# A change to a kernel

A Trainium2 kernel in raw Bass. Each change is traced through the code before it is run; then its result is given, and at the end why.

## The inputs

From the reference program:

~~~python
D_MODEL = 1024
BATCH = 1
SEQ = 1024
DEPTH = 1
DEC_BATCH = 1
DEC_SEQ = 512
PAST_LEN = 128
D_MIX = D_MODEL
HEAD_DIM = 64
CONV_W = 3 * D_MIX // 8
FOURIER_W = D_MIX // 4
SGU_W = D_MIX - CONV_W - FOURIER_W
CONV_HEADS = CONV_W // HEAD_DIM
FOURIER_GROUPS = FOURIER_W // HEAD_DIM
SGU_HEADS = SGU_W // HEAD_DIM
CONV_K = 3
CHUNK = 128
IN_W = 3 * CONV_W + FOURIER_W + 2 * SGU_W
SPLITS = (CONV_W, 2 * CONV_W, 3 * CONV_W, 3 * CONV_W + FOURIER_W, 3 * CONV_W + FOURIER_W + SGU_W)
N_EXPERTS = 16
CAPACITY_FACTOR = 2
D_EXPERT = D_MODEL
N_MOD = 6
EPS = 1e-6
kernel_name = 'hybrid_parallel_conv_fourier_sgu_ec_moe_encoder'
_drawn_inputs = setup_inputs
def setup_inputs(seed: int = 0) -> dict:
    key = jax.random.key(seed)
    ks = jax.random.split(key, 24)
    nrm = jax.random.normal
    f32 = jnp.float32
    return {
        'x_prompt': nrm(ks[0], (BATCH, SEQ, D_MODEL), f32),
        'x_sample': nrm(ks[1], (DEC_BATCH, DEC_SEQ, D_MODEL), f32),
        'c_prompt': nrm(ks[2], (BATCH, D_MODEL), f32),
        'c_sample': nrm(ks[3], (DEC_BATCH, D_MODEL), f32),
        'w_ada': nrm(ks[4], (DEPTH, D_MODEL, N_MOD * D_MODEL), f32) * (0.5 * D_MODEL ** -0.5),
        'b_ada': nrm(ks[5], (DEPTH, N_MOD * D_MODEL), f32) * 0.02,
        'g_mix': 1.0 + 0.02 * nrm(ks[6], (DEPTH, D_MODEL), f32),
        'w_in': nrm(ks[7], (DEPTH, D_MODEL, IN_W), f32) * D_MODEL ** -0.5,
        'conv_w': nrm(ks[8], (DEPTH, CONV_K, CONV_W), f32) * CONV_K ** -0.5,
        'g_sgu': 1.0 + 0.02 * nrm(ks[9], (DEPTH, SGU_W), f32),
        'w_spatial': nrm(ks[10], (DEPTH, SGU_HEADS, CHUNK, CHUNK), f32) * CHUNK ** -0.5,
        'b_spatial': 1.0 + 0.02 * nrm(ks[11], (DEPTH, SGU_HEADS, CHUNK), f32),
        'g_grp': 1.0 + 0.02 * nrm(ks[12], (DEPTH, D_MIX), f32),
        'w_out': nrm(ks[13], (DEPTH, D_MIX, D_MODEL), f32) * D_MIX ** -0.5,
        'g_ffn': 1.0 + 0.02 * nrm(ks[14], (DEPTH, D_MODEL), f32),
        'w_router': nrm(ks[15], (DEPTH, D_MODEL, N_EXPERTS), f32) * D_MODEL ** -0.5,
        'w_gate': nrm(ks[16], (DEPTH, N_EXPERTS, D_MODEL, D_EXPERT), f32) * D_MODEL ** -0.5,
        'w_up': nrm(ks[17], (DEPTH, N_EXPERTS, D_MODEL, D_EXPERT), f32) * D_MODEL ** -0.5,
        'w_down': nrm(ks[18], (DEPTH, N_EXPERTS, D_EXPERT, D_MODEL), f32) * D_EXPERT ** -0.5,
        'g_final': 1.0 + 0.02 * nrm(ks[19], (D_MODEL,), f32),
    }
def setup_inputs(seed=0):
    import zlib
    import numpy as np
    out = dict(_drawn_inputs(seed))
    spreads = {}
    factors = {'g_mix': 5.952,
     'g_sgu': 8.0,
     'b_spatial': 8.0,
     'g_grp': 8.0,
     'g_ffn': 8.0,
     'g_final': 2.829}
    for name, (base, spread) in spreads.items():
        noise = np.random.default_rng([zlib.crc32(name.encode()), seed]).standard_normal(out[name].shape)
        drawn = base * np.exp(spread * noise) if base else spread * noise
        out[name] = __import__('jax').numpy.asarray(drawn.astype(out[name].dtype))
    for name, factor in factors.items():
        out[name] = (out[name] * factor).astype(out[name].dtype)
    return out
~~~

## The kernel

This version passes the check below. Parts that the changes do not touch are left out, as marked.

~~~python
import numpy as np
import concourse.bass as bass
from concourse import mybir
P = 128
D = 1024
KB = D // P
W = (1024, 512)
BASE = (0, W[0])
TOK = sum(W)
NT = TOK // P
GT = 4
GW = GT * P
# ... lines 13 to 21 left out
NE = 16
CAP_P, CAP_S = 2 * W[0] // NE, 2 * W[1] // NE
CAP = CAP_P + CAP_S
CAPS = (CAP_P, CAP_S)
# ... lines 26 to 28 left out
CW = 256
N_CH = 12
RAW = 4
SPL = 6
# ... lines 33 to 43 left out
BLOCKS = (range(0, 3), range(3, 5), range(5, 8))
SPLIT_ORDER = [b for k in NORMS for b in BLOCKS[k]]
ROUTER = {2: (("tokens", 5), ("blocks", 6)), 3: (("logits", 6),), 4: (("tokens", 6), ("blocks", 7)), 5: (("logits", 7),),
# ... lines 47 to 51 left out
def z_steps(s):
    order = ["zf0", "zf1", "zv0", "ab0", "zv1", "vt0", "zv2", "vt1", "zu0", "vt2", "zu1", "zu2", "zc0", "sv0", "za0", "zb0",
             "zc1", "za1", "ssq2", "zb1", "zc2", "za2", "zb2"]
    out, blocks, ada = [], 0, 0
    for name in order:
        step = (name[:-1], int(name[-1]))
        out.append(step)
        if step[0] in COL:
            blocks += 1
            for _ in range(2 if s == 0 and blocks >= len(FIRST) else 0):
# ... lines 62 to 81 left out
def bank_events():
# ... lines 83 to 116 left out
    for s in range(2):
        for n, (kind, i) in enumerate(z_steps(s)):
# ... lines 119 to 141 left out
            for what, t in ROUTER.get(n, ()) if s else ():
                if what == "tokens":
                    job("lt", 0, t)
                if what == "blocks":
# ... lines 146 to 172 left out
                    job("ssq", s, 0)
            if t == 0:
                job("ssq", s, 1)
            if t >= 2 and (s, t) != (1, TL[1] - 1):
                job("lg", s, t - 2)
        if s == 0:
            x_blocks(1, 0, 0, 4)
            for kind, i in FIRST:
                opened(kind, 1, i, 0)
            x_blocks(1, 0, 4, KB)
            for kind, i in FIRST:
                filled(kind, 1, i, 0)
    job("lt", 1, 1)
    job("lg", 1, 2)
    job("lt", 1, 2)
    router_blocks(1, 3)
    job("lg", 1, 3)
    job("lt", 1, 3)
    for g in range(NG[1]):
        job("aff", 1, g)
    for k in range(GT):
        opened("xe", k)
    opened("warm")
    job("idx", 1)
    return events
def drainer_of(key):
    name = key[0]
    if name in ("adam", "mod", "ada"):
        return "dve_mod"
    if name == "ssq":
        return "dve_sums"
    if name == "h2T" and key[1] and key[2] in (TL[1] - 3, TL[1] - 2):
        return "act"
    if name in ("hT", "h2T"):
        return "act" if key[3] % 2 == 0 else "dve"
    if name == "ab":
        return "dve" if key[3] else "act"
    if name == "out":
        return "act" if key[3] == NORMS[0] and key[1:3] != (1, TL[1] - 1) else "dve"
    return "act" if name in ("zc", "zf", "zu", "zv", "vt", "lg", "even") else "dve"
ADA_HALF = {("adam", 0): 0, ("mod", 0): 1, ("adam", 1): 0, ("mod", 1): 1, ("ada", 0): 0, ("ada", 1): 1, ("ada", 2): 0,
            ("ada", 3): 1}
def bank_plan(events):
    home, before, user, now_open, left = {}, {}, {}, set(), {b: -1 for b in range(8)}
    last_ada = max(n for n, (what, key) in enumerate(events) if key in ADA_HALF)
    for n, (what, key) in enumerate(events):
# ... lines 219 to 221 left out
        elif key[0] == "xe":
# ... lines 223 to 235 left out
def dft_constants():
# ... lines 237 to 241 left out
        both = np.stack([np.cos(ang), -np.sin(ang)], 3) / np.sqrt(s * HD)
# ... lines 243 to 248 left out
    return {"dft_0": seq(W[0]), "dft_1": seq(W[1]), "dft_head": head.astype(np.float32),
            "ident": np.eye(P, dtype=np.float32)}
def encoder_kernel(nc, a, y_p, y_s):
    K = 1024
# ... lines 253 to 301 left out
    raw = at("raw", 0, [RAW, KB * CW])
    xe = at("xe", 32 * K, [2, D])
    xT = at("xT", 40 * K, [KB, 2 * CAP], F32R)
    hid = at("hid", 52 * K, [FB, 2 * CAP], F32R)
    whi = at("whi", 64 * K, [SPL, KB * CW], F32R)
    wlo = at("wlo", 112 * K, [SPL, KB * CW], F32R)
    gu_l = at("gu_l", 160 * K, [2, 2, CAP])
    gu = at("gu", 163 * K, [2, 2, CAP])
    sg = at("sg", 166 * K, [2, CAP])
    hidf = at("hidf", 167.5 * K, [2, CAP])
# ... lines 312 to 326 left out
    ident = small("ident_sb", [P])
# ... lines 328 to 358 left out
    ps = nc.alloc_psum_tensor("ps", [P, 8, GW], F32)
# ... lines 360 to 370 left out
    home, before = bank_plan(events)
# ... lines 372 to 384 left out
    def bank(*key):
        return ps[:, home[key], :]
    def ada_bank(*key):
        return bank(*key)[:, AW * ADA_HALF[key]:AW * (ADA_HALF[key] + 1)]
# ... lines 389 to 432 left out
    xe_in, scattered, late_rounds = sems("xe_in", "scattered", "late_rounds")
# ... lines 434 to 444 left out
    w_hi, w_split = sems("w_hi", "w_split")
    t_filled, t_hi, t_lo = sems("t_filled", "t_hi", "t_lo")
    gu_filled, lo_copied, gu_summed = sems("gu_filled", "lo_copied", "gu_summed")
    silu_done, hid_done, hid_hi, hid_lo = sems("silu_done", "hid_done", "hid_hi", "hid_lo")
    d_used, ysl_copied, ye_sum, ye_ready, ye_free = sems("d_used", "ysl_copied", "ye_sum", "ye_ready", "ye_free")
    gate_cur, idx_cur, first_rows, prompt_in, prompt_hi, prompt_lo = sems(
        "gate_cur", "idx_cur", "first_rows", "prompt_in", "prompt_hi", "prompt_lo")
    ssf_ready, var_f, std_f, rsf_ready, fin_ready = sems("ssf_ready", "var_f", "std_f", "rsf_ready", "fin_ready")
    accg_in, rows_sum, ssr_ready, var_r, std_r, rows_ready, rows_out, root_set = sems(
        "accg_in", "rows_sum", "ssr_ready", "var_r", "std_r", "rows_ready", "rows_out", "root_set")
    x_of = (a["x_prompt"][0], a["x_sample"][0])
    seq_of = [0] * TL[0] + [1] * TL[1]
    def x_rows(tt):
        s = seq_of[tt]
        return x_of[s][P * (tt - T0[s]):P * (tt - T0[s] + 1), :]
    def out_rows(tt):
        s = seq_of[tt]
        return (y_p, y_s)[s][0, P * (tt - T0[s]):P * (tt - T0[s] + 1), :]
    w_in, w_ada, w_out = a["w_in"][0], a["w_ada"][0], a["w_out"][0]
    w_g = a["w_gate"][0].rearrange("e (k p) f -> e p k f", p=P)
    w_u = a["w_up"][0].rearrange("e (k p) f -> e p k f", p=P)
    w_d = a["w_down"][0].rearrange("e (k p) f -> e p k f", p=P)
    def first_of(k, first, end):
        return ps[:, k, 0:2 * CAP].rearrange("p (a n) -> p a n", a=2)[:, :, first:end]
    def load_chunk(eng, e, j):
        slot = raw[:, j % RAW, :]
        if j < 8:
            src = (w_g, w_u)[j % 2][e, :, :, CW * (j // 2):CW * (j // 2 + 1)]
            dst = slot.rearrange("p (k f) -> p k f", k=KB)
        else:
            src = w_d[e, :, 2 * (j - 8):2 * (j - 8) + 2, :]
            dst = slot.rearrange("p (k f) -> p k f", k=2)
        eng.dma_start(dst, src).then_inc(raw_in[j % RAW], 16)
    with nc.Block() as block:
        @block.sync
        def _(sp):
            for name, at_row, n in (("c_prompt", V_C, 8), ("c_sample", V_C + 8, 8), ("g_mix", V_GMIX, 8),
                                    ("g_grp", V_GGRP, 8), ("g_sgu", V_GSGU, 3)):
                sp.dma_start(rows[at_row:at_row + n, :], a[name].rearrange("a (b n) -> (a b) n", n=P)
                             ).then_inc(rows_in, 16)
            sp.dma_start(rows[V_CONV:V_CONV + 9, :], a["conv_w"].rearrange("a k (b n) -> (a k b) n", n=P)
                         ).then_inc(rows_in, 16)
            def load_stream(n):
                c = stream[n]
# ... lines 489 to 572 left out
            with sp.Fori(0, NE - 1) as e:
                for j in range(N_CH):
                    sp.wait_ge(w_split, e * N_CH + (j + 1))
# ... lines 576 to 580 left out
            for j in range(N_CH - RAW):
                sp.wait_ge(w_split, (NE - 1) * N_CH + j + 1)
# ... lines 583 to 586 left out
            sp.wait_ge(t_filled, NE * 4)
            for tt in range(NT):
                if 2 <= tt < 10 and tt % 2 == 0:
                    sp.wait_ge(w_split, (NE - 1) * N_CH + 8 + tt // 2)
# ... lines 591 to 599 left out
        def _(pool):
# ... lines 601 to 623 left out
            def gather(e, copies):
# ... lines 625 to 628 left out
                pool.indirect_dma_start(xe[:, 0, :], None, h2_d, bass.IndirectOffsetOnAxis(ap=icur[:, 0:1], axis=0)
                                        ).then_inc(xe_in, 16)
                pool.indirect_dma_start(xe[:, 1, 0:D // 2], None, h2_half,
# ... lines 632 to 636 left out
                pool.wait_ge(ye_ready, e * 3 + 3)
                pool.sem_inc(pool_tick, 1)
                pool.indirect_dma_start(acc_d, bass.IndirectOffsetOnAxis(ap=iscat[:, 0:1], axis=0), ye[:, 0, :],
                                        None, compute_op=ALU.add).then_inc(scattered, 16)
                pool.indirect_dma_start(acc_d, bass.IndirectOffsetOnAxis(ap=iscat[0:CAP_S, 1:2], axis=0),
                                        ye[0:CAP_S, 1, :], None, compute_op=ALU.add).then_inc(scattered, 16)
                pool.wait_ge(scattered, e * 32 + 32)
                pool.nop().then_inc(ye_free, 1)
            pool.wait_ge(routed, 3)
            wait_filled(pool, "out", 1, TL[1] - 1, 1, 1)
            for i in range(GT):
                pool.wait_ge(h2_out[i], 16 * TL[0] // GT)
            pool.tensor_copy(icur[:, 0:1], rowg[:, 0, 0:1]).then_inc(idx_cur, 1)
            pool.wait_ge(idx_cur, 1)
            pool.indirect_dma_start(xe[:, 0, :], None, h2_d[0:W[0], :],
                                    bass.IndirectOffsetOnAxis(ap=icur[:, 0:1], axis=0)).then_inc(xe_in, 16)
            for i in range(2):
                pool.wait_ge(x2_out[i], 16 * NT // 2)
# ... lines 655 to 660 stand in the diff
            pool.wait_ge(routed, 7)
            with pool.Fori(0, NE - 1) as e:
                pool.wait_ge(t_filled, e * 4 + 4)
                gather(e + 1, e * 2 + 2)
                scatter(e, e * 2 + 3)
            pool.tensor_copy(iscat[:, :], rowid[:, :, NE - 1:NE].rearrange("p a b -> p (a b)")).then_inc(idx_cur, 1)
            pool.wait_ge(gu_filled, NE * FB)
            pool.wait_ge(idx_cur, NE * 2)
            pool.indirect_dma_start(accg[:, 0, :], None, acc_d, bass.IndirectOffsetOnAxis(ap=iscat[:, 0:1], axis=0)
                                    ).then_inc(accg_in, 16)
            pool.indirect_dma_start(accg[0:CAP_S, 1, :], None, acc_d,
                                    bass.IndirectOffsetOnAxis(ap=iscat[0:CAP_S, 1:2], axis=0)).then_inc(accg_in, 16)
            pool.wait_ge(fin_out, 16 * NT)
            pool.wait_ge(rows_ready, 1)
            pool.indirect_dma_start(y_p[0], bass.IndirectOffsetOnAxis(ap=iscat[:, 0:1], axis=0), ye[:, 0, :], None
                                    ).then_inc(rows_out, 16)
            pool.wait_ge(rows_ready, 2)
            pool.indirect_dma_start(y_s[0], bass.IndirectOffsetOnAxis(ap=rowy[0:CAP_S, 0:1], axis=0),
                                    ye[0:CAP_S, 1, :], None).then_inc(rows_out, 16)
        @block.scalar
        def _(act):
# ... lines 682 to 690 left out
            def split_hi(c):
# ... lines 692 to 705 left out
                act.activation(dst, wraw[:, n % RS, :], ACT.Copy).then_inc(ws_hi, 1)
# ... lines 707 to 714 left out
            act.dma_start(ident[:, :], a["ident"]).then_inc(small_in, 16)
# ... lines 716 to 721 left out
            act.activation(silw[:, :, 0:2], silc[:, :].rearrange("p (s k) -> p k s", s=2), ACT.Copy
# ... lines 723 to 733 left out
            def hT_drains(s, g, pairs):
                act.wait_ge(gsm_ready, 2 if pairs.stop <= 2 else 4)
                cols = slice(GW * g, GW * (g + 1))
                for i in pairs:
# ... lines 738 to 742 left out
                    step(act.activation(tmp, bank("hT", s, g, 2 * i), ACT.Identity, bias=shift_of(s, 2 * i),
                                        scale=scale_of(s, 2 * i)))
                    after_step()
                    drain(act.activation(hT[s][:, 0, 2 * i, cols], tmp, ACT.Copy), "hT", s, g, 2 * i)
                    act.wait_ge(ht_mod, n + 1)
                    act.activation(hT[s][:, 0, 2 * i + 1, cols], ht_d[s][n % 2][:, :], ACT.Copy).then_inc(hT_hi, 1)
            def router_step(n):
                for what, t in ROUTER.get(n, ()):
                    if what == "blocks":
# ... lines 752 to 756 left out
            def squares(s, k, blocks):
                for b in blocks:
# ... lines 759 to 766 left out
            def mixers(s):
# ... lines 768 to 771 left out
                for g in range(NG[s]):
                    cols = slice(GW * g, GW * (g + 1))
                    for kind, i in FIRST:
                        wait_filled(act, kind, s, i, g)
                        drain(act.activation(zfT[s][:, i, cols], bank(kind, s, i, g), ACT.Copy), kind, s, i, g)
                for n, (kind, i) in enumerate(z_steps(s)):
# ... lines 778 to 786 left out
                    for g in range(NG[s]):
                        cols = slice(GW * g, GW * (g + 1))
                        if kind == "zc":
# ... lines 790 to 792 left out
                            drain(act.activation(zca[s][:, cols], bank("zc", s, i, g), ACT.Copy), "zc", s, i, g)
                        if kind == "zu":
# ... lines 795 to 798 left out
                            drain(act.activation(Y[s][:, 5 + i, cols], bank("zu", s, i, g), ACT.Gelu_apprx_tanh),
                                  "zu", s, i, g)
                        if kind == "zv":
# ... lines 802 to 805 left out
                            drain(act.activation(vF[s][:, m % 2, :], bank("zv", s, i, g), ACT.Gelu_apprx_tanh),
                                  "zv", s, i, g)
                        if kind == "vt":
# ... lines 809 to 811 left out
                            drain(act.activation(v[s][:, GT * g:GT * (g + 1), P * i:P * (i + 1)],
                                                 bank("vt", s, i, g).rearrange("p (a n) -> p a n", a=GT), ACT.Copy),
                                  "vt", s, i, g)
                    if kind == "ab":
                        if s:
                            act.wait_ge(h2_ready, T0[1])
                        for c in range(TL[s] // 2):
                            wait_filled(act, "ab", s, c, 0)
                            drain(act.activation(AB[s][:, c, 1, :, :, :].rearrange("p a b c -> p (a b c)"),
                                                 bank("ab", s, c, 0), ACT.Copy), "ab", s, c, 0)
# ... lines 822 to 834 left out
            def y_split_hi(s, blocks):
                for b in blocks:
                    act.activation(Yhl[s][:, :, b, 0, :], Y[s][:, b, :].rearrange("p (g n) -> p g n", n=GW), ACT.Copy,
                                   scale=VT[:, V_GGRP + b:V_GGRP + b + 1]).then_inc(y_hi, 1)
            def mixers_end(s):
# ... lines 840 to 851 left out
                for fb in range(2):
                    wait_filled(act, "even", s, fb)
                    drain(act.activation(Y[s][:, 3 + fb, half:2 * half].rearrange("p (k q) -> p q k", q=2),
                                         bank("even", s, fb)[:, 0:half].rearrange("p (q k) -> p q k", q=2), ACT.Copy),
# ... lines 856 to 864 left out
            def h2T_drain(s, t):
                for half in range(2):
# ... lines 867 to 870 left out
                    drain(act.activation(h2T[:, GT * half:GT * (half + 1), :].rearrange("p b n -> p (b n)"),
                                         bank("h2T", s, t, half), ACT.Copy), "h2T", s, t, half)
# ... lines 873 to 887 left out
            def lg_drain(s, t):
                wait_filled(act, "lg", s, t)
                wait_lgt_free(act, s, t)
                drain(act.activation(lgT[:, :], bank("lg", s, t)[:, 0:P], ACT.Copy), "lg", s, t)
            def residual(s):
                act.wait_ge(ones_set, 2)
                for t in range(TL[s]):
# ... lines 895 to 897 left out
                    for h in range(2) if tt < NT - 1 else ():
# ... lines 899 to 904 left out
                        drain(act.activation(x2[:, tt % 2, GW * h:GW * (h + 1)], bank("out", s, t, NORMS[0], h), ACT.Copy,
# ... lines 906 to 940 left out
                for g in range(NG[0]):
                    hT_drains(0, g, range(2 * half, 2 * half + 2))
                if not half:
                    split_next()
            mixers(0)
            mixers_end(0)
            residual(0)
            mixers(1)
            mixers_end(1)
            residual(1)
            softmax_exp(1)
            def split(e, j, free=None):
                act.wait_ge(raw_in[j % RAW], e * (16 * N_CH // RAW) + 16 * (j // RAW + 1))
                if free:
                    act.wait_ge(*free)
                act.activation(whi[:, j % SPL, :], raw[:, j % RAW, :], ACT.Copy).then_inc(w_hi, 1)
            def first_tokens_hi():
                for k in range(4):
                    act.wait_ge(prompt_in, k + 1)
                    act.activation(xT[:, k:k + 5:4, 0:CAP_P], first_of(k, 0, CAP_P), ACT.Copy).then_inc(prompt_hi, 1)
                for k in range(4):
                    act.wait_ge(t_filled, k + 1)
                    act.activation(xT[:, k:k + 5:4, CAP_P:CAP], first_of(k, CAP_P, CAP), ACT.Copy).then_inc(t_hi, 1)
            def tokens_hi(e):
                for k in range(4):
                    act.wait_ge(t_filled, e * 4 + (k + 1))
                    act.activation(xT[:, k:k + 5:4, 0:CAP],
                                   ps[:, k, 0:2 * CAP].rearrange("p (a n) -> p a n", a=2), ACT.Copy).then_inc(t_hi, 1)
            def hidden_hi(e, f):
                act.wait_ge(hid_done, e * FB + (f + 1))
                act.activation(hid[:, f, 0:CAP], hidf[:, f % 2, :], ACT.Copy).then_inc(hid_hi, 1)
            def final_square(t):
                act.wait_ge(fin_in[t], 16)
                if t:
                    act.wait_ge(ssf_ready, t)
                else:
                    act.wait_ge(ye_sum, NE)
                act.activation(ysl[:, :], fin[t][:, :], ACT.Square, accum_out=ssf[:, t:t + 1]).then_inc(ssf_ready, 1)
            def final_rsqrt(n):
                first, end = FIN_GROUPS[n]
                act.wait_ge(var_f, n + 1)
                act.activation(rsf[:, first:end], rsf[:, first:end], ACT.Sqrt).then_inc(std_f, 1)
            def expert(e, last=False):
                for f in range(FB):
                    b = 2 * (f % 2)
                    act.wait_ge(gu_filled, e * FB + (f + 1))
                    act.activation(gu_l[:, f % 2, :, :], ps[:, b:b + 2, CAP:2 * CAP], ACT.Copy).then_inc(lo_copied, 1)
                    if f:
                        hidden_hi(e, f - 1)
                    split(e, f + 4)
# ... lines 991 to 1004 left out
                if not last:
                    for i in range(2):
                        split(e + 1, i)
                    tokens_hi(e + 1)
                    for i in range(2):
                        split(e + 1, 2 + i, (d_used, e * 4 + (i + 1)))
                act.wait_ge(d_used, e * 4 + 4)
                act.activation(ysl[0:CAP_S, :].rearrange("p (a n) -> p a n", a=2), ps[CAP_S:2 * CAP_S, 6:8, :],
                               ACT.Copy).then_inc(ysl_copied, 1)
# ... lines 1014 to 1017 left out
            for i in range(2):
                split(0, i)
            first_tokens_hi()
            for i in range(2, 4):
                split(0, i)
# ... lines 1023 to 1032 left out
        def _(pe):
            order = [0]
            def open_bank(*key):
                assert events[order[0]] == ("open", key), (key, events[order[0]])
                order[0] += 1
                if before[key]:
                    wait_drained(pe, *before[key])
                return bank(*key)
# ... lines 1041 to 1046 left out
            def ada_mix(half):
                open_bank("adam", half)
# ... lines 1049 to 1054 left out
            def mod_columns(half):
                open_bank("mod", half)
                wait_drained(pe, "adam", half)
                for m in range(2):
                    tr = pe.transpose(ada_bank("mod", half)[:, P * m:P * (m + 1)], stage_m[:, half, P * m:P * (m + 1)],
                                      ident[:, :])
                fill(tr, "mod", half)
            def ada(c):
                n, k = c // KB, c % KB
                if k == 0:
                    open_bank("ada", n)
# ... lines 1066 to 1076 left out
            def x_blocks(s, g, first, end):
                pe.wait_ge(xn_ready, T0[s] + GT * (g + 1))
                for b in range(first, end):
                    out = open_bank("hT", s, g, b)
                    for t in range(GT):
                        tr = pe.transpose(out[:, P * t:P * (t + 1)], xg[s][:, g, t, P * b:P * (b + 1)], ident[:, :])
# ... lines 1083 to 1087 left out
            def z_first(s, g, i):
                if i == 0:
                    for kind, b in FIRST:
                        open_bank(kind, s, b, g)
                wait_pair(s, g, i)
                for k in (2 * i, 2 * i + 1):
                    for kind, b in FIRST:
# ... lines 1095 to 1097 left out
                        for w, h in ((0, 0), (0, 1), (1, 0)):
                            ins = mm(bank(kind, s, b, g), slot_of(c)[:, w, P * k:P * (k + 1)],
# ... lines 1100 to 1102 left out
            def w_in_block(s, kind, i):
                c = ("wi", s, kind, i)
                out = [open_bank(kind, s, i, g) for g in range(NG[s])]
# ... lines 1106 to 1115 left out
            def mixers(s):
                for i in range(KB // 2):
                    wait_pair(s, NG[s] - 1, i)
                for n, (kind, i) in enumerate(z_steps(s)):
# ... lines 1120 to 1124 left out
                    elif kind == "vt":
                        for g in range(NG[s]):
                            wait_drained(pe, "zv", s, i, g)
                            out = open_bank("vt", s, i, g)
                            for t in range(GT):
                                tr = pe.transpose(out[:, P * t:P * (t + 1)],
                                                  vF[s][:, (NG[s] * i + g) % 2, P * t:P * (t + 1)], ident[:, :])
                            fill(tr, "vt", s, i, g)
                    elif kind == "ab":
                        for g in range(NG[s]):
                            wait_drained(pe, "zf", s, 1, g)
                        for c in range(TL[s] // 2):
                            par, u = divmod(c, TL[s] // 4)
                            for half in range(2):
                                first = par + 2 * P * u + half * (W[s] // 2)
                                out = open_bank("ab", s, c, half)
# ... lines 1141 to 1149 left out
                    for what, t in ROUTER.get(n, ()) if s else ():
                        if what == "tokens":
                            router_tokens(0, t)
                        if what == "blocks":
# ... lines 1154 to 1158 left out
            def square_sums(s, k):
                pe.wait_ge(sq_added, 5 * s + {2: 2, 0: 4, 1: 5}[k])
                pe.wait_ge(ones_set, 1)
                out = open_bank("ssq", s, k)
# ... lines 1163 to 1165 left out
            def gating(s):
                pe.wait_ge(v_ready, T0[s] + TL[s])
                wait_drained(pe, "wsp", 1)
                for i in range(3):
                    for g in range(NG[s]):
                        out = open_bank("sv", s, i, g)
# ... lines 1172 to 1178 left out
            def sequence_dft(s):
                half, quarter, chunks = W[s] // 2, W[s] // 4, TL[s] // 4
                for par, name in enumerate(("even", "odd")):
                    out = [open_bank(name, s, fb) for fb in range(2)]
# ... lines 1183 to 1197 left out
            def w_out_tile(s, t):
                tile = slice(P * (t % GT), P * (t % GT + 1))
                for k in NORMS:
# ... lines 1201 to 1203 left out
                    blocks = BLOCKS[k]
                    out = [open_bank("out", s, t, k, h) for h in range(2)]
                    if t == 0:
                        pe.wait_ge(y_lo, KB * s + (6, 8, 3)[k])
                        if s == 0:
                            pe.wait_ge(ws_lo, max(split_n["wo", b] for b in blocks) + 1)
                    for b in blocks:
                        for y, w in ((0, 0), (0, 1), (1, 0)):
                            for h in range(2):
                                last = b == blocks[-1] and y == 1
                                ins = mm(out[h], Yhl[s][:, t // GT, b, y, tile], wo[:, b, w, GW * h:GW * (h + 1)],
                                         b == blocks[0] and y == w == 0, last)
# ... lines 1216 to 1219 left out
            def router_blocks(s, t):
                for half in range(2):
# ... lines 1222 to 1225 left out
                    out = open_bank("h2T", s, t, half)
                    for b in range(GT):
                        col = P * (GT * half + b)
                        tr = pe.transpose(out[:, P * b:P * (b + 1)], h2[:, t % GT, col:col + P], ident[:, :])
                    fill(tr, "h2T", s, t, half)
            def router_logits(s, t):
                out = open_bank("lg", s, t)
# ... lines 1233 to 1239 left out
            def router_tokens(s, t):
                out = open_bank("lt", s, t)
# ... lines 1242 to 1244 left out
            def affinity_rows(s):
                pe.wait_ge(aff_ready, s + 1)
                for g in range(NG[s]):
                    out = open_bank("aff", s, g)
                    for t in range(GT):
                        tr = pe.transpose(out[0:NE, P * t:P * (t + 1)], affm[s][:, GT * g + t, :], ident[:, :])
                    fill(tr, "aff", s, g)
            def index_columns(s):
                pe.wait_ge(topk_ready, s + 1)
                out = open_bank("idx", s)
                cap = CAPS[s]
                pe.transpose(out[0:cap, 0:NE], vals[0:NE, 0:cap], ident[0:NE, 0:NE])
                fill(pe.transpose(out[:, NE:2 * NE], idxf[0:NE, 0:P], ident[0:NE, 0:NE]), "idx", s)
            pe.wait_ge(rows_in, 16 * 6)
            pe.wait_ge(small_in, 16 * 2)
            out = open_bank("vec")
            fill(pe.transpose(out[:, 0:V_N], rows[0:V_N, :], ident[0:V_N, 0:V_N]), "vec")
            pe.wait_ge(wsp_in, 16)
            for n, heads in enumerate((range(4), range(4, N_SGU))):
                out = open_bank("wsp", n)
                for i, h in enumerate(heads):
                    tr = pe.transpose(out[:, P * i:P * (i + 1)], wsp6[:, h, :], ident[:, :])
# ... lines 1267 to 1306 left out
                        if i < 2:
                            x_blocks(1, 0, 2 * i + 4, 2 * i + 6)
            router_tokens(1, 1)
            router_logits(1, 2)
            router_tokens(1, 2)
            router_blocks(1, 3)
            router_logits(1, 3)
            router_tokens(1, 3)
            affinity_rows(1)
            def first_tokens():
                for k in range(4):
                    open_bank("xe", k)
                    pe.wait_ge(xe_in, 16)
                    for i in range(2):
                        cols = slice(P * (k + 4 * i), P * (k + 4 * i + 1))
                        tr = pe.transpose(ps[:, k, CAP * i:CAP * i + CAP_P], xe[:, 0, cols], ident[:, :])
                    tr.then_inc(prompt_in, 1)
            def sample_tokens():
                pe.wait_ge(xe_in, 32)
                for k in range(4):
                    pe.transpose(first_of(k, CAP_P, CAP), xe[:, 1, P * k:P * (k + 1)], ident[:, :]).then_inc(t_filled, 1)
                pe.wait_ge(prompt_lo, 4)
            def keep_clock(n):
                for _ in range(n):
                    pe.transpose(bank("warm")[:, 0:P], ident[:, :], ident[:, :])
            first_tokens()
            open_bank("warm")
            pe.wait_ge(late_rounds, 1)
            keep_clock(28)
            index_columns(1)
            keep_clock(28)
            def tokens(e):
                pe.wait_ge(xe_in, e * 32 + 32)
                for k in range(4):
                    for i in range(2):
                        cols = slice(P * (k + 4 * i), P * (k + 4 * i + 1))
                        pe.transpose(ps[:, k, CAP * i:CAP * i + CAP_P], xe[:, 0, cols], ident[:, :])
                    both = ps[:, k, 0:2 * CAP].rearrange("p (a n) -> p a n", a=2)[:, :, CAP_P:CAP]
                    pe.transpose(both, xe[:, 1, P * k:P * (k + 1)], ident[:, :]).then_inc(t_filled, 1)
            def product(out, slot, f):
                for k in range(KB):
                    w = slice(CW * k + P * (f % 2), CW * k + P * (f % 2) + P)
                    if k:
                        pe.matmul(out[:, 0:CAP], wlo[:, slot, w], xT[:, k, 0:CAP], start=False, stop=False,
                                  skip_group_check=True)
                    mm = pe.matmul(out[:, 0:2 * CAP], whi[:, slot, w], xT[:, k, :], start=k == 0, stop=k == KB - 1,
                                   skip_group_check=True)
                    if not k:
                        pe.matmul(out[:, 0:CAP], wlo[:, slot, w], xT[:, k, 0:CAP], start=False, stop=False,
                                  skip_group_check=True)
                return mm
            def down(e, k):
                for f in (2 * k, 2 * k + 1):
                    part = slice(0, CAP_P), slice(2 * CAP - CAP_P, 2 * CAP)
                    start, stop = f == 0, f == FB - 1
                    for n in range(2):
                        w = slice(D * (f % 2) + GW * n, D * (f % 2) + GW * (n + 1))
                        pe.matmul(ps[:, 4 + n, :], hid[:, f, part[0]], whi[:, (8 + k) % SPL, w], start=start, stop=False)
                        pe.matmul(ps[:, 4 + n, :], hid[:, f, part[0]], wlo[:, (8 + k) % SPL, w], start=False, stop=False)
                    for n in range(2):
                        w = slice(D * (f % 2) + GW * n, D * (f % 2) + GW * (n + 1))
                        pe.matmul(ps[:, 4 + n, :], hid[:, f, part[1]], whi[:, (8 + k) % SPL, w], start=False, stop=stop)
                    both = hid[:, f, CAP_P:CAP_P + 2 * CAP_S]
                    for n in range(2):
                        w = slice(D * (f % 2) + GW * n, D * (f % 2) + GW * (n + 1))
                        pe.matmul(ps[:, 6 + n, :], both, whi[:, (8 + k) % SPL, w], start=start, stop=False)
                        mm = pe.matmul(ps[:, 6 + n, :], both, wlo[:, (8 + k) % SPL, w], start=False, stop=stop)
                mm.then_inc(d_used, 1)
            def expert(e, last=False):
                for f in range(FB):
                    c, b = f // 2, 2 * (f % 2)
                    if f == 0:
                        pe.wait_ge(t_lo, e * 4 + 4)
                    if f >= 2:
                        pe.wait_ge(gu_summed, e * FB + (f - 1))
                    if f % 2 == 0:
                        pe.wait_ge(w_split, e * N_CH + (2 * c + 1))
                    product(ps[:, b, :], 2 * c % SPL, f)
                    if f % 2 == 0:
                        pe.wait_ge(w_split, e * N_CH + (2 * c + 2))
                    product(ps[:, b + 1, :], (2 * c + 1) % SPL, f).then_inc(gu_filled, 1)
                for k in range(4):
                    pe.wait_ge(w_split, e * N_CH + (9 + k))
# ... lines 1390 to 1402 left out
        def _(dve):
# ... lines 1404 to 1411 left out
            def split_lo(c):
                dve.wait_ge(ws_hi, split_n[c] + 1)
                pair_of = wo[:, c[1], :, :] if c[0] == "wo" else slot_of(c)
                dve.tensor_tensor(pair_of[:, 1, :], wraw[:, raw_n[c] % RS, :], pair_of[:, 0, :].bitcast(F32),
                                  ALU.subtract).then_inc(ws_lo, 1)
# ... lines 1417 to 1425 left out
            step(dve.tensor_tensor(sel[:, :], ident[:, 0:NE], ident[:, 32:32 + NE], ALU.add))
            for j in (2, 3):
                after_step()
                ins = dve.tensor_tensor(sel[:, :], sel[:, :], ident[:, 32 * j:32 * j + NE], ALU.add)
                step(ins) if j < 3 else ins.then_inc(sel_ready, 1)
            wait_filled(dve, "vec")
            drain(dve.tensor_copy(VT[:, :], bank("vec")[:, 0:V_N]), "vec")
# ... lines 1433 to 1449 left out
            def hT_drains(s, g, pairs):
                cols = slice(GW * g, GW * (g + 1))
                for i in pairs:
# ... lines 1453 to 1455 left out
                    dve.tensor_scalar(tmp, bank("hT", s, g, b), scale_of(s, b), shift_of(s, b),
                                      ALU.mult, ALU.add).then_inc(ht_mod, 1)
                    wait_drained(dve, "hT", s, g, b - 1)
                    dve.tensor_tensor(hT[s][:, 1, b - 1, cols], ht_a[s][n % 2][:, :],
                                      hT[s][:, 0, b - 1, cols].bitcast(F32), ALU.subtract).then_inc(hT_lo, 1)
                    dve.wait_ge(hT_hi, n + 1)
                    drain(dve.tensor_tensor(hT[s][:, 1, b, cols], tmp, hT[s][:, 0, b, cols].bitcast(F32),
                                            ALU.subtract), "hT", s, g, b)
# ... lines 1464 to 1491 left out
            def ab_drains(s):
                for c in range(TL[s] // 2):
# ... lines 1494 to 1496 left out
                    step(dve.tensor_tensor(both[0], both[1], bank("ab", s, c, 1), ALU.add))
                    after_step()
                    drain(dve.tensor_tensor(both[1], both[1], bank("ab", s, c, 1), ALU.subtract), "ab", s, c, 1)
# ... lines 1500 to 1505 left out
            def rs_var(s, k):
                tiles = slice(T0[s], T0[s] + TL[s])
                wait_filled(dve, "ssq", s, k)
                drain(dve.tensor_scalar(rsy[:, tiles, k], bank("ssq", s, k)[:, 0:TL[s]],
# ... lines 1510 to 1516 left out
            def mixers(s, between):
# ... lines 1518 to 1521 left out
                for n, (kind, i) in enumerate(z_steps(s)):
# ... lines 1523 to 1532 left out
                    for g in range(NG[s]):
                        cols = slice(GW * g, GW * (g + 1))
                        if kind == "za":
                            wait_filled(dve, "za", s, i, g)
                            wait_drained(dve, "zc", s, i, g)
                            drain(dve.tensor_tensor(zca[s][:, cols], bank("za", s, i, g), zca[s][:, cols], ALU.mult),
                                  "za", s, i, g)
                        if kind == "zb":
                            wait_filled(dve, "zb", s, i, g)
                            drain(dve.tensor_tensor(Y[s][:, i, cols], bank("zb", s, i, g), cv[s][:, cols], ALU.mult),
# ... lines 1543 to 1561 left out
            def gating(s):
                dve.wait_ge(bsp_in, 16 * N_SGU)
                for i in range(3):
                    for g in range(NG[s]):
# ... lines 1566 to 1569 left out
                        step(dve.scalar_tensor_tensor(
                            out=svt[:, :].rearrange("p (a n) -> p a n", a=GT),
                            in0=bank("sv", s, i, g).rearrange("p (a n) -> p a n", a=GT),
# ... lines 1573 to 1579 left out
            def y_split_lo(s, blocks):
                for b in blocks:
                    n_y[0] += 1
                    dve.wait_ge(y_hi, n_y[0])
                    dve.scalar_tensor_tensor(out=Yhl[s][:, :, b, 1, :],
                                             in0=Y[s][:, b, :].rearrange("p (g n) -> p g n", n=GW),
                                             scalar=VT[:, V_GGRP + b:V_GGRP + b + 1],
                                             in1=Yhl[s][:, :, b, 0, :].bitcast(F32), op0=ALU.mult, op1=ALU.subtract
                                             ).then_inc(y_lo, 1)
            def mixers_end(s):
# ... lines 1590 to 1597 left out
                for fb in range(2):
                    wait_filled(dve, "odd", s, fb)
                    wait_drained(dve, "even", s, fb)
                    o = bank("odd", s, fb)[:, 0:half].rearrange("p (q k) -> p q k", q=2)
# ... lines 1602 to 1604 left out
                    drain(dve.tensor_tensor(e, e, o, ALU.subtract), "odd", s, fb)
# ... lines 1606 to 1611 left out
            def h2T_drain(s, t):
# ... lines 1613 to 1616 left out
                drain(dve.tensor_copy(h2T[:, GT:KB, :].rearrange("p b n -> p (b n)"), bank("h2T", s, t, 1)),
                      "h2T", s, t, 1)
            def lt_drain(s, t):
                wait_filled(dve, "lt", s, t)
                drain(dve.tensor_copy(L[s][:, t, :], bank("lt", s, t)[:, 0:NE]), "lt", s, t)
            def last_tile():
# ... lines 1623 to 1628 left out
                for k in NORMS:
                    to = x if k == NORMS[0] else h
                    for n, cols in enumerate(half):
                        wait_filled(dve, "out", s, t, k, n)
                        drain(dve.scalar_tensor_tensor(out=to[:, cols], in0=bank("out", s, t, k, n),
# ... lines 1634 to 1658 left out
            def residual(s):
                dve.wait_ge(gtm_in, 16 * (s + 1))
                for t in range(TL[s]):
# ... lines 1662 to 1671 left out
                    for k, before in zip(NORMS[1:], NORMS):
# ... lines 1673 to 1675 left out
                        for h in range(2):
# ... lines 1677 to 1679 left out
                            drain(dve.scalar_tensor_tensor(out=o, in0=bank("out", s, t, k, h),
# ... lines 1681 to 1711 left out
            def softmax(s):
# ... lines 1713 to 1716 left out
                dve.tensor_tensor(L2[s][:, :, :], L[s][:, 0:n, :], smax[:, 0:n, :].to_broadcast([P, n, NE]), ALU.subtract
# ... lines 1718 to 1725 left out
            def aff_drains(s):
# ... lines 1727 to 1730 left out
                for g in range(NG[s]):
                    wait_filled(dve, "aff", s, g)
                    for q in range(2):
                        first, end = max(GW * g, half * q), min(GW * (g + 1), half * (q + 1))
                        if first < end:
                            ins = dve.tensor_copy(aff[HALF_AT * q:HALF_AT * q + NE, first - half * q:end - half * q],
                                                  bank("aff", s, g)[0:NE, first - GW * g:end - GW * g])
# ... lines 1738 to 1753 left out
            def topk_end(s):
# ... lines 1755 to 1763 left out
                step(dve.tensor_tensor(i0, i0, where, ALU.subtract))
# ... lines 1765 to 1774 left out
            def chosen(s):
# ... lines 1776 to 1783 left out
                if s:
                    dve.tensor_scalar(icur[:, 1:2], bank("idx", 1)[:, NE:NE + 1], 2.0, halfrow[:, 0:1], ALU.mult, ALU.add
                                      ).then_inc(first_rows, 1)
                dve.tensor_copy(gates[0:cap, s, :], bank("idx", s)[0:cap, 0:NE]).then_inc(routed, 1)
                dve.tensor_scalar(rowid[0:cap, s, :], bank("idx", s)[0:cap, NE:2 * NE], float(BASE[s]), None, ALU.add
                                  ).then_inc(routed, 1)
                if s:
                    dve.tensor_scalar(rowg[:, 1, :], bank("idx", 1)[:, NE:2 * NE], 2.0, halfrow[:, 0:1], ALU.mult, ALU.add
                                      ).then_inc(routed, 1)
                else:
                    dve.tensor_copy(rowg[:, 0, :], bank("idx", 0)[:, NE:2 * NE]).then_inc(routed, 1)
                if s:
                    dve.tensor_copy(rowy[0:cap, :], bank("idx", 1)[0:cap, 2 * NE - 1:2 * NE]).then_inc(routed, 1)
# ... lines 1797 to 1815 left out
            for n, (h0, h1) in enumerate(((0, 4), (4, N_SGU))):
                wait_filled(dve, "wsp", n)
                drain(dve.tensor_copy(wspT[:, h0:h1, :].rearrange("p a n -> p (a n)"),
                                      bank("wsp", n)[:, 0:P * (h1 - h0)]), "wsp", n)
# ... lines 1820 to 1829 left out
            def routing_of_prompt(n):
                for what, t in ROUTER.get(n, ()):
                    if what == "tokens":
                        lt_drain(0, t)
                    if what == "blocks":
# ... lines 1835 to 1837 left out
                        dve.wait_ge(h2_out[j], 16 * TL[0] // GT)
                    softmax(0)
                if n == AFF_STEP:
                    aff_drains(0)
                for _ in range(ROUNDS.get(n, 0)):
                    topk_eight(0, n_round[0])
                    n_round[0] += 1
            def first_tokens_lo(k):
                dve.wait_ge(prompt_hi, k + 1)
                dve.tensor_tensor(xT[:, k:k + 5:4, CAP:CAP + CAP_P], first_of(k, 0, CAP_P),
                                  xT[:, k:k + 5:4, 0:CAP_P].bitcast(F32), ALU.subtract).then_inc(prompt_lo, 1)
            n_round = [0]
            mixers(1, routing_of_prompt)
            assert n_round[0] == CAP_P // 8
            mixers_end(1)
            residual(1)
            softmax(1)
# ... lines 1855 to 1862 stand in the diff
                dve.wait_ge(w_hi, e * N_CH + (j + 1))
                dve.tensor_tensor(wlo[:, j % SPL, :], raw[:, j % RAW, :], whi[:, j % SPL, :].bitcast(F32), ALU.subtract
                                  ).then_inc(w_split, 1)
            def tokens_lo(e):
                for k in range(4):
                    dve.wait_ge(t_hi, e * 4 + (k + 1))
                    dve.tensor_tensor(xT[:, k:k + 5:4, CAP:2 * CAP],
                                      ps[:, k, 0:2 * CAP].rearrange("p (a n) -> p a n", a=2),
                                      xT[:, k:k + 5:4, 0:CAP].bitcast(F32), ALU.subtract).then_inc(t_lo, 1)
            def hidden_lo(e, f):
                dve.wait_ge(hid_hi, e * FB + (f + 1))
                for dst, src in ((CAP, slice(CAP_P, CAP)), (CAP + CAP_S, slice(0, CAP_P))):
                    n = src.stop - src.start
                    dve.tensor_tensor(hid[:, f, dst:dst + n], hidf[:, f % 2, src], hid[:, f, src].bitcast(F32), ALU.subtract
                                      ).then_inc(hid_lo, 1)
            def outputs(e):
                dve.tensor_copy(gcur[:, :], gates[:, :, bass.ds(e, 1)].rearrange("p a b -> p (a b)")
# ... lines 1880 to 1894 left out
            def expert(e, last=False):
                for f in range(FB):
                    b = 2 * (f % 2)
                    dve.wait_ge(lo_copied, e * FB + (f + 1))
                    dve.tensor_tensor(gu[:, f % 2, :, :], ps[:, b:b + 2, 0:CAP], gu_l[:, f % 2, :, :], ALU.add).then_inc(gu_summed, 1)
                    if f:
                        hidden_lo(e, f - 1)
                    split(e, f + 4)
# ... lines 1903 to 1905 left out
                if not last:
                    for i in range(2):
                        split(e + 1, i)
                    tokens_lo(e + 1)
                    for i in range(2):
                        split(e + 1, 2 + i)
# ... lines 1912 to 1933 left out
            def last_outputs():
# ... lines 1935 to 1943 left out
                dve.wait_ge(d_used, e * 4 + 4)
                for n in range(2):
                    cols = slice(GW * n, GW * (n + 1))
                    dve.scalar_tensor_tensor(out=ye[:, 0, cols], in0=ps[:, 4 + n, :], scalar=gcur[:, 0:1],
                                             in1=gtf_b[:, 0, cols], op0=ALU.mult, op1=ALU.mult).then_inc(ye_ready, 1)
                dve.wait_ge(ye_ready, e * 3 + 2)
                dve.wait_ge(accg_in, 32)
                dve.tensor_tensor(ye[:, 0, :], ye[:, 0, :], accg[:, 0, :], ALU.add).then_inc(rows_sum, 1)
                dve.wait_ge(ysl_copied, NE)
                y = ye[0:CAP_S, 1, :]
                dve.tensor_tensor(y.rearrange("p (a n) -> p a n", a=2), ps[0:CAP_S, 6:8, :],
                                  ysl[0:CAP_S, :].rearrange("p (a n) -> p a n", a=2), ALU.add).then_inc(ye_sum, 1)
                dve.wait_ge(ye_sum, NE + 1)
                dve.scalar_tensor_tensor(out=y, in0=y, scalar=gcur[0:CAP_S, 1:2], in1=gtf_b[0:CAP_S, 1, :],
                                         op0=ALU.mult, op1=ALU.mult).then_inc(ye_ready, 1)
                dve.wait_ge(ye_ready, e * 3 + 3)
                dve.tensor_tensor(y, y, accg[0:CAP_S, 1, :], ALU.add).then_inc(rows_sum, 1)
# ... lines 1961 to 1968 stand in the diff
                                  xT[:, k:k + 5:4, CAP_P:CAP].bitcast(F32), ALU.subtract).then_inc(t_lo, 1)
            for i in range(2, 4):
                split(0, i)
            dve.wait_ge(gtf_in, 32)
            with dve.Fori(0, NE - 1) as e:
                expert(e)
            expert(NE - 1, last=True)
            last_outputs()
_INS = ["x_prompt", "x_sample", "c_prompt", "c_sample", "w_ada", "b_ada", "g_mix", "w_in", "conv_w", "g_sgu",
        "w_spatial", "b_spatial", "g_grp", "w_out", "g_ffn", "w_router", "w_gate", "w_up", "w_down", "g_final"]
_OUTS = [(1, w, D) for w in W]
def kernel(**inputs):
    import concourse.bacc as bacc
    from concourse.bass_utils import run_bass_kernel_spmd
    nc = bacc.Bacc("TRN2", target_bir_lowering=False, num_devices=1)
    sent, aps = {}, {}
    arrays = {name: np.ascontiguousarray(inputs[name]) for name in _INS} | dft_constants()
    for name, x in arrays.items():
        sent[f"in_{name}"] = x
        aps[name] = nc.dram_tensor(f"in_{name}", x.shape, mybir.dt.from_np(x.dtype), kind="ExternalInput").ap()
    outs = [nc.dram_tensor(f"out_{i}", s, F32, kind="ExternalOutput").ap() for i, s in enumerate(_OUTS)]
    encoder_kernel(nc, aps, *outs)
    r = run_bass_kernel_spmd(nc, [sent], core_ids=[0])
    return tuple(r.results[0][f"out_{i}"] for i in range(2))
~~~

## The check

Each version is built for the chip and then run in the instruction-level simulator with its race detector on. The run must end, and the outputs must be finite and agree with the reference within bounds. A version can fail by a data race, a semaphore race, a deadlock, NaN or inf, wrong values, a read of memory that it has not written, or a refusal by the build. The simulator fills memory that was never written with NaN and refuses most reads of bytes that still belong to an earlier tile. The race detector takes semaphore waits and drains, with what follows from them, as order. Queue order serves between TensorE's matmuls and transposes, except in the row-tile case below; on another engine it does not order a compute instruction's write after an earlier compute instruction's read, whatever the distance. It also counts as data races, when nothing orders them, two engines on one PSUM bank and 32-partition quadrant, reads included; two matmuls from different row tiles of one tiling mode into one bank and quadrant; and two Pool instructions in which different Q7 cores both read or both write the same 16 partitions, the cores being counted from each operand's start partition. A wait on an engine's compute instruction covers its earlier compute instructions. Most reads of SBUF or PSUM bytes last written under another tensor's name are refused, padding included.

## Change 1, to the kernel above

~~~diff
--- before.py
+++ after.py
@@ -655,6 +655,8 @@
             for i in range(GT):
                 pool.wait_ge(h2_out[i], 16 * NT // GT)
             pool.nop().then_inc(ye_free, 1)
+            pool.wait_ge(w_hi, 1)
+            pool.tensor_tensor(wlo[:, 0, :], raw[:, 0, :], whi[:, 0, :].bitcast(F32), ALU.subtract).then_inc(w_split, 1)
             pool.wait_ge(first_rows, 1)
             pool.indirect_dma_start(xe[:, 1, 0:D // 2], None, h2_half,
                                     bass.IndirectOffsetOnAxis(ap=icur[:, 1:2], axis=0)).then_inc(xe_in, 16)
@@ -1855,8 +1857,6 @@
             aff_drains(1)
             for n in range(CAP_S // 8):
                 topk_eight(1, n)
-                if n < 4:
-                    first_tokens_lo(n)
             topk_end(1)
             chosen(1)
             def split(e, j):
@@ -1961,8 +1961,10 @@
                 for n in range(2):
                     rows_final(n)
             dve.memset(tick[:, 0:1], 0.0).then_inc(ye_sum, 1)
-            for i in range(2):
-                split(0, i)
+            dve.wait_ge(w_split, 1)
+            split(0, 1)
+            for k in range(4):
+                first_tokens_lo(k)
             for k in range(4):
                 dve.wait_ge(t_hi, k + 1)
                 dve.tensor_tensor(xT[:, k:k + 5:4, CAP + CAP_P:2 * CAP], first_of(k, CAP_P, CAP),
~~~

### Trace

1. Hunks.
- Hunk 1 (Pool): adds a wait on `w_hi` ≥ 1, then the low split of chunk 0: reads `raw[:, 0]` and `whi[:, 0]`, writes `wlo[:, 0]`, increments `w_split`.
- Hunk 2 (DVE): removes `first_tokens_lo(n)`, n = 0..3, from the top-k loop, and with it the waits `prompt_hi` ≥ 1..4. It reads PSUM banks 0..3, writes `xT`, increments `prompt_lo`.
- Hunk 3 (DVE): drops `split(0, 0)`, adds a wait on `w_split` ≥ 1, keeps `split(0, 1)`, and places the four `first_tokens_lo(k)` after it.

2. Pool operands. All three are SBUF tiles on 128 partitions starting at 0; `wlo` is F32R, `whi` is read as F32. No PSUM operand appears. Whether the build accepts an F32R output from Pool, the Trainium skill does not say; this stays open.

3. Inputs of the Pool split. ACT `split(0, 0)` waits `raw_in[0]` ≥ 16, writes `whi[:, 0]`, and increments `w_hi` to 1. `pool.wait_ge(w_hi, 1)` therefore covers both the `raw` load and `whi`. Both are written under their own names.

4. `w_split` now has two incrementers. Pool gives 1. DVE waits ≥ 1 before `split(0, 1)`, which gives 2, and every later increment is DVE's. Value 1 can only be Pool's, so the PE wait `e * N_CH + (2 * c + 1)` = 1 and the SP wait j = 0 are unambiguous. The total for expert 0 remains 12, and the last wait, (15)·12 + 12 = 192, is unchanged. The next write of `wlo[:, 0]` is j = 6 by DVE, behind its wait on 1. ACT's reuse of `whi[:, 0]` at j = 6 follows `gu_filled` ≥ 3, behind PE's `w_split` waits. No semaphore race here.

5. Does `wlo[:, 0]` overwrite live bytes? It sits at 112 K, aliased with earlier tensors. Pool has passed `routed` ≥ 3, the last `out` fill, all `h2_out` and `x2_out` counts, and `w_hi` ≥ 1, which follows ACT's `softmax_exp(1)`. DVE formerly wrote it after `chosen(1)`; Pool can now write during the top-k rounds. The tensors laid over 112 K–120 K are in lines left out.

6. Pool neighbours. Before the new instruction stand a `nop`, DMAs and the `icur[:, 0:1]` copy, itself waited on by `idx_cur` ≥ 1. After it come `first_rows` ≥ 1 and a gather. No bytes are shared with these.

7. Deadlock question. Pool needs `w_hi` ≥ 1: ACT's `split(0, 0)` waits on `raw_in` only; lines 1014–1017 before it are left out. Formerly DVE's in-loop `prompt_hi` waits required ACT to pass both splits before top-k ended, so those splits do not depend on `chosen(1)`. DVE order now: `chosen(1)` gives `first_rows`; `w_split` ≥ 1 comes from Pool; `split(0, 1)` needs `w_hi` ≥ 2; `first_tokens_lo(k)` needs `prompt_hi` from ACT's first loop, which needs only `prompt_in`. PE's `sample_tokens` increments `t_filled` four times before `pe.wait_ge(prompt_lo, 4)`. No cycle forms among the printed waits.

8. The moved PSUM reads. `first_tokens_lo(k)` reads `first_of(k, 0, CAP_P)`: bank k, all 128 partitions, columns 0–127 and 192–319. `sample_tokens` writes `first_of(k, CAP_P, CAP)`: bank k, columns 128–191 and 320–383, all quadrants. What orders them? The writes wait on `pe.wait_ge(xe_in, 32)`; the wait `prompt_lo` ≥ 4 stands after the four transposes. In the passing version the chain was: DVE reads in the top-k loop, then `topk_end(1)`, `chosen(1)` incrementing `first_rows`, Pool's wait, the gather, `xe_in` = 32, PE. A wait on the DVE instruction covers its earlier ones, so the reads preceded the writes.

9. After the change the reads come after the `first_rows` increment, so that chain no longer includes them. Forward order: DVE's waits before read k are `w_split` ≥ 1, `w_hi` ≥ 2 and `prompt_hi` ≥ k + 1. All three come from instructions that precede the `t_filled` waits on ACT or the gather on Pool, so none follows the sample transposes. For k = 0: DVE reads bank 0, PE writes bank 0, unordered. The same holds for k = 1, k = 2 and k = 3. The call site of `sample_tokens` (lines 1390–1402) is left out; the printed function has no wait before its transposes other than `xe_in`, and the diff leaves PE untouched. The Trainium skill, "PSUM — Partial Sum Buffer", states that two engines on one bank and quadrant collide even at disjoint columns.

10. A second pair. ACT's second loop in `first_tokens_hi` reads bank k after `t_filled` ≥ k + 1 only. It does not wait on `prompt_lo`, so its read of bank k is also unordered with DVE's moved read; reads against reads count.

11. ACT's own prompt reads versus the sample transposes. They were ordered through DVE's `prompt_hi` waits ahead of `first_rows`. Those waits left with hunk 2, so ACT's reads of banks 0..3 lose that order too, as does any printed order against PE.

12. Weighing. The semaphore counts hold and no deadlock shows. The F32R Pool output and the aliasing at 112 K are possible faults resting on unseen behaviour. The missing order on banks 0..3 between PE's sample transposes, ACT's reads and DVE's moved reads exists on every schedule. The forecast is a data race, a PSUM bank conflict.

Verdict before the run: it fails with a data race (chance of passing: 7 in 100).

### Result

The version failed with a data race.

~~~text
PsumBankConflict: PSUM bank conflict (core 0): PE WRITE(ps) and the earlier DVE READ(ps) both use PSUM bank 0, partitions 0-31, and nothing orders them: the earlier instruction is DVE instruction #527 and engine PE is only synchronized with DVE instructions through #524.
Prior Instruction I-6760 : DVE TensorTensor wait:S[prompt_hi]>=1 out=[dt.float32r@xT_129_set+192:[[3072, 128], [1536, 2], [1, 128]]] in=[dt.float32@ps_set:[[4096, 128], [192, 2], [1, 128]], dt.float32@xT_129_set:[[3072, 128], [1536, 2], [1, 128]]] op=AluOpType.subtract  update:S[prompt_lo]++1
Current Instruction I-4838 :  PE Matmult wait:S[xe_in]>=32 out=[dt.float32@ps_set+128:[[4096, 128], [192, 2], [1, 64]]] in=[dt.float32@ident_sb_155_set:[[128, 128], [1, 128]], dt.float32@xe_128_set+1024:[[2048, 128], [1, 128]]] start_tensor_calc=True stop_tensor_calc=True is_transpose=True tile_size=(128, 128) tile_position=(0, 0)  update:S[t_filled]++1
~~~

## Trying a fix

Step 9 found it: DVE #527 (I-6760, `prompt_hi` ≥ 1) reads bank 0; PE I-4838 writes it behind `xe_in` ≥ 32, and PE knows DVE only through #524. `sample_tokens` must wait on `prompt_lo` ≥ 4 before transposing, which also orders steps 10 and 11.

~~~diff
--- before.py
+++ after.py
@@ -1326,7 +1326,7 @@
             def sample_tokens():
                 pe.wait_ge(xe_in, 32)
+                pe.wait_ge(prompt_lo, 4)
                 for k in range(4):
                     pe.transpose(first_of(k, CAP_P, CAP), xe[:, 1, P * k:P * (k + 1)], ident[:, :]).then_inc(t_filled, 1)
-                pe.wait_ge(prompt_lo, 4)
             def keep_clock(n):
                 for _ in range(n):
~~~

Each `prompt_lo` increment follows ACT's `prompt_hi`, so four of them put every prompt read of banks 0 to 3 before the sample transposes, and ACT's second reads follow through `t_filled`. DVE reaches four without `t_filled` or `t_hi`, so no cycle shows. All counts stay. The remaining risk is a hidden fault in the Pool split or in its two-engine `w_split` count. Pool issues that split before the gather that PE awaited, and nothing was reported there, so passing looks likely. Chance of passing: 88 in 100.

The patched version passed the check.

The pass confirms that waiting on `prompt_lo` ≥ 4 before the sample transposes orders banks 0 to 3, and that no further fault shows in the check; the patched version was not run on a chip. The patch cures the fault and keeps all of the change. It gives up any overlap of the sample transposes with Pool's split, `split(0, 1)` and the moved reads. The printed lines show another place to mend: a Pool wait on `prompt_lo` ≥ 4 after Pool's split and before the sample gather would carry the same order to PE through `xe_in` (not run).

## Why change 1 failed

The deciding rule is that two engines on one bank and quadrant need an order even at disjoint columns; the Trainium skill, "PSUM — Partial Sum Buffer", states it. That page reports status 1004 and mostly wrong reads when such accesses overlap in time, so a chip would be harmed on any run in which the two do overlap (not run). Before the change the reads preceded `chosen(1)`, and `first_rows` with Pool's gather carried that order to PE.

The trace in hindsight. Steps 8 and 9 decided it, and both hold.

Step 9 rested on the left-out call site of `sample_tokens`. The message bears it out: PE's waits cover DVE only through #524, and the read is #527. Which instruction #524 is, and which wait covers it, the message does not tell.

The build accepted Pool's F32R output, which settles what step 2 left open. Step 5 rested on left-out aliasing; the patched version keeps the Pool split and passes, so the check finds nothing there (chip not run).

The pairs of steps 10 and 11 are not reported by the failing run. The patched version orders both.

To carry over. When a PSUM read moves later on its queue, find which increment used to follow it and which accesses of other engines to that bank and quadrant relied on that increment, reads and disjoint columns included. Check whether the protecting wait stands before or after those accesses.
